# A change to a kernel

A Trainium2 kernel in Tile. Each change is traced through the code before it is run; then its result is given, and at the end why.

## The inputs

From the reference program:

~~~python
D_MODEL = 1024
BATCH = 1
SEQ = 256
DEPTH = 2
HEAD_DIM = 64
Q_BLOCK = 128
GLA_HEADS = 4
GLA_DK = 64
GLA_DV = 128
GLA_GATE_RANK = 16
GLA_GATE_TAU = 16.0
GLA_CHUNK = 64
DSA_HEADS = 8
IDX_HEADS = 8
IDX_DIM = 64
DSA_TOPK_MAX = 256
FOX_HEADS = 8
FORGET_BIAS_MEAN = 2.0
DIL_HEADS = 8
DIL_PATTERNS = ((128, 1), (512, 4), (2048, 16))
REL_BUCKETS = 32
REL_MAX_DIST = 2048
REL_HEADS = 8
D_FF = 2816
N_EXPERTS = 8
TOP_K = 2
D_FF_EXPERT = 3584
ALPHA = (2 * DEPTH) ** 0.25
BETA = (8 * DEPTH) ** -0.25
LN_EPS = 1e-5
AB_SPLITS = (GLA_HEADS * GLA_DK, GLA_HEADS * GLA_DK, GLA_HEADS * GLA_DV, GLA_HEADS * GLA_DV, GLA_GATE_RANK,
             DSA_HEADS * HEAD_DIM, DSA_HEADS * HEAD_DIM, DSA_HEADS * HEAD_DIM,
             IDX_HEADS * IDX_DIM, IDX_DIM, IDX_HEADS)
CD_SPLITS = (FOX_HEADS * HEAD_DIM, FOX_HEADS * HEAD_DIM, FOX_HEADS * HEAD_DIM, FOX_HEADS,
             DIL_HEADS * HEAD_DIM, DIL_HEADS * HEAD_DIM, DIL_HEADS * HEAD_DIM)
W_AB = sum(AB_SPLITS)
def setup_inputs(seed=0):
    out = dict(first_inputs(seed))
    for name, value in second_inputs(seed + 1).items():
        if name != "x":
            out[name + "_2"] = value
    return out
def setup_inputs(seed=0):
    import zlib
    import numpy as np
    out = dict(_drawn_inputs(seed))
    spreads = {}
    factors = {'b_gate_a': 4.054,
     'g_norm_a': 8.0,
     'b_forget': 33.664,
     'mix_norm_g_2': 5.167,
     'conv_b_2': 9.813,
     'conv_ln_g_2': 18.81,
     'conv_ln_b_2': 19.562,
     'ffn_norm_g_2': 3.972,
     'final_norm_g_2': 7.738}
    for name, (base, spread) in spreads.items():
        noise = np.random.default_rng([zlib.crc32(name.encode()), seed]).standard_normal(out[name].shape)
        drawn = base * np.exp(spread * noise) if base else spread * noise
        out[name] = jnp.asarray(drawn.astype(out[name].dtype))
    for name, factor in factors.items():
        out[name] = (out[name] * factor).astype(out[name].dtype)
    return out
~~~

## The kernel

This version passes the check below. Parts that the changes do not touch are left out, as marked.

~~~python
import math
from contextlib import ExitStack
import numpy as np
import concourse.bass as bass
import concourse.tile as tile
from concourse import mybir
from concourse._compat import with_exitstack
F32 = mybir.dt.float32
F32R = mybir.dt.float32r
BF16 = mybir.dt.bfloat16
I32 = mybir.dt.int32
U32 = mybir.dt.uint32
AF = mybir.ActivationFunctionType
ALU = mybir.AluOpType
AX = mybir.AxisListType
P = 128
D = 1024
T = 256
NEG = -1e30
ALPHA = 4.0 ** 0.25
FF = 2816
FFE = 3584
NE = 8
R_RAW = 3
N_SPLIT = 3
AHEAD = 2
NATIVE2 = ()
class Stream:
    def __init__(self, tc, raw_pool, pool, blocks, n_raw=R_RAW, n_split=N_SPLIT, ahead=AHEAD, native=()):
        self.tc, self.nc = tc, tc.nc
        self.raw_slots = [(raw_pool, "wraw")] * n_raw
        self.split_slots = [pool] * n_split
        self.blocks, self.native = blocks, native
        self.base_ahead = ahead
        self.ready, self.raws = [], []
        self.n_raw = self.n_used = 0
        self.more_raw = self.more_split = ([], 0)
        self.first = False
    def more(self, blocks, *pools):
        self.more_raw = ([(p, t) for p, t, n in pools for _ in range(n)], self.n_used + blocks)
    def wider(self, blocks, pool, n):
        self.more_split = ([pool] * n, self.n_used + blocks)
    @staticmethod
    def _slot(base, more, i):
        slots = base + more[0] if i < more[1] else base
        return slots[i % len(slots)]
    def _load(self):
        pool, tag = self._slot(self.raw_slots, self.more_raw, self.n_raw)
        raw = pool.tile([P, 2048], F32, tag=tag, name="wraw")
        for c in self._parts(self.n_raw):
            self.nc.sync.dma_start(raw[:, c], self.blocks[self.n_raw][:, c])
        self.n_raw += 1
        self.raws.append(raw)
    def _parts(self, i):
        return [slice(0, 2048)] if i else [slice(0, 1024), slice(1024, 2048)]
    def _split(self):
        nc = self.nc
        i = self.n_used + len(self.ready)
        raw = self.raws.pop(0)
        if i in self.native:
            self.ready.append((raw, None))
            return
        pool = self._slot(self.split_slots, self.more_split, i)
        wh = pool.tile([P, 2048], F32R, tag="wh", name="wh")
        wl = pool.tile([P, 2048], F32R, tag="wl", name="wl")
        for c in self._parts(i):
            nc.scalar.activation(wh[:, c], raw[:, c], AF.Copy)
            nc.vector.tensor_tensor(wl[:, c], raw[:, c], wh[:, c].bitcast(F32), op=ALU.subtract)
        self.ready.append((wh, wl))
    def take(self):
        if self.first:
            with self.tc.high_priority():
                self._fill()
        else:
            self._fill()
        self.n_used += 1
        return self.ready.pop(0)
    def _fill(self):
        n = len(self.blocks)
        deep = len(self.raw_slots)
        if self.n_used < self.more_raw[1]:
            deep = max(deep, min(deep + len(self.more_raw[0]), self.more_raw[1] - self.n_used))
        while self.n_raw < min(self.n_used + deep, n):
            self._load()
        ahead = self.base_ahead
        if self.n_used < self.more_split[1]:
            ahead += len(self.more_split[0])
        while self.n_used + len(self.ready) < min(self.n_used + 1 + ahead, self.n_raw):
            self._split()
@with_exitstack
def tile_model(ctx, tc, io, out, upto=None):
    nc = tc.nc
    cp = ctx.enter_context(tc.tile_pool(name="cp", bufs=1))
    xp = ctx.enter_context(tc.tile_pool(name="xp", bufs=6))
    rawp = ctx.enter_context(tc.tile_pool(name="rawp", bufs=R_RAW))
    wp = ctx.enter_context(tc.tile_pool(name="wp", bufs=N_SPLIT))
    sp = ctx.enter_context(tc.tile_pool(name="sp", bufs=4))
    ps = ctx.enter_context(tc.tile_pool(name="ps", bufs=1, space=bass.MemoryType.PSUM))
    def ffn_order(w1, w3, w2, n, lag=1):
        r = []
        for j in range(n):
            r += [w1[j], w3[j]]
            if j >= lag:
                r.append(w2[j - lag])
        return r + [w2[j] for j in range(n - lag, n)]
    NF, NM = FF // 256, FFE // 256
# ... lines 107 to 111 left out
    order += moe_order
    second = len(order)
    order += [io["w_in2"][i] for i in range(10)] + [io["w_out2"][i] for i in range(4)]
    order += ffn_order(io["w1_2"], io["w3_2"], io["w2_2"], NF)
    ws = Stream(tc, rawp, wp, order, native=[second + i for i in NATIVE2])
    groups = {"acc": (0, 1, 2, 3), "mm": (4, 5, 6, 7), "lg4": (0, 1, 2, 3), "lg": (2, 3), "ppt": (4, 5), "po": (6,),
              "pj": (7,), "acc0": (0, 1), "acc1": (2, 3)}
    turns = {g: 0 for g in groups}
    def bank(group, name):
        i = groups[group][turns[group] % len(groups[group])]
        turns[group] += 1
        return ps.tile([P, 512], F32, tag="bank%d" % i, name=name)
    def mmt(name="mm"):
        return bank("mm", name)
    def mm(o, l, r, start, stop):
        nc.tensor.matmul(o, l, r, start=start, stop=stop, skip_group_check=True)
    def mm3(o, lh, ll, rh, rl, start, stop):
        mm(o, lh, rh, start, False)
        mm(o, lh, rl, False, False)
        mm(o, ll, rh, False, stop)
    def split_to(oh, ol, src):
        nc.scalar.activation(oh, src, AF.Copy)
        nc.vector.tensor_tensor(ol, src, oh.bitcast(F32), op=ALU.subtract)
    def tok(tt):
        return slice(tt * P, (tt + 1) * P)
    def half(nh):
        return slice(nh * 512, (nh + 1) * 512)
    def load_const(pool, name):
        ap = io[name]
        t = pool.tile(list(ap.shape), F32, tag=name, name=name, bufs=1)
        nc.gpsimd.dma_start(t, ap)
        return t
    def bcast(pool, ap, name):
        t = pool.tile([P, D], F32, tag=name, name=name, bufs=1)
        nc.gpsimd.dma_start(t, ap.partition_broadcast(P))
        return t
    def ln_params(pool, gi):
        return bcast(pool, io["ln_g"][gi], "lng"), bcast(pool, io["ln_b"][gi], "lnb")
    def transpose_tile(src, tt, oh, ol, full=None, group="mm"):
        for kk in range(2):
            pt = bank(group, "ptr")
            for j in range(4):
                k = kk * 4 + j
                nc.tensor.transpose(pt[:, tok(j)], src[:, tok(k)], ident)
            v = pt.rearrange("p (j t) -> p j t", j=4)
            ks = slice(kk * 4, kk * 4 + 4)
            split_to(oh[:, ks, tok(tt)], ol[:, ks, tok(tt)], v)
            if full is not None:
                nc.scalar.activation(full[:, ks, tok(tt)], v, AF.Copy)
    def new_xT():
        h = xp.tile([P, 8, T], F32R, tag="b8", name="xTh")
        l = xp.tile([P, 8, T], F32R, tag="b8", name="xTl")
        return h, l
    def new_oT():
        h = xp.tile([P, 8, T], F32R, tag="b8", name="oTh")
        l = xp.tile([P, 8, T], F32R, tag="b8", name="oTl")
        return h, l
    def take8():
        return [w if w is None else w.rearrange("p (k n) -> p k n", k=8) for w in ws.take()]
    def take2():
        return [w.rearrange("p (k n) -> p k n", k=2) for w in ws.take()]
    def proj_cols(xT, full=None, group="mm"):
        wh, wl = take8()
        o = bank(group, "pc")
        for ct in range(2):
            for k in range(8):
                oc = o[:, ct * 256:(ct + 1) * 256]
                if wl is None:
                    mm(oc, wh[:, k, tok(ct)], full[:, k, :], k == 0, k == 7)
                else:
                    mm3(oc, wh[:, k, tok(ct)], wl[:, k, tok(ct)], xT[0][:, k, :], xT[1][:, k, :], k == 0, k == 7)
        return o.rearrange("p (c t) -> p c t", c=2)
    def proj_tok(xT, n=1, group="mm"):
        w_ = [take8() for _ in range(n)]
        o_ = [bank(group, "pt") for _ in range(n)]
        for tt in range(2):
            for (wh, wl), o in zip(w_, o_):
                for k in range(8):
                    mm3(o[:, tt * 256:(tt + 1) * 256], xT[0][:, k, tok(tt)], xT[1][:, k, tok(tt)],
                        wh[:, k, :], wl[:, k, :], k == 0, k == 7)
        o_ = [o.rearrange("p (c t) -> p c t", c=2) for o in o_]
        return o_ if n > 1 else o_[0]
    def proj_small(xT, w, name):
        o = mmt("psm")
        for k in range(8):
            for i, (a, b) in enumerate(((0, 0), (0, 1), (1, 1), (1, 0))):
                mm(o[:8, :T], w[a][:, k, :], xT[b][:, k, :], k == 0 and i == 0, k == 7 and i == 3)
        s_ = sp.tile([8, T], F32, tag="psm", name="psm", bufs=1)
        nc.vector.tensor_copy(s_, o[:8, :T])
        r = mmt(name)[:, :16].rearrange("p (t h) -> p t h", t=2)
        for tt in range(2):
            nc.tensor.transpose(r[:, tt, :], s_[:, tok(tt)], ident[:8, :8])
        return r
    def out_mms(acc, oT, w, k0, tt, first, last):
        for kk in range(2):
            for nh in range(2):
                mm3(acc[nh], oT[0][:, k0 + kk, tok(tt)], oT[1][:, k0 + kk, tok(tt)],
                    w[0][:, kk, half(nh)], w[1][:, kk, half(nh)], first and kk == 0, last and kk == 1)
    def new_acc(t):
        return [bank("acc%d" % t, "acc%d" % nh) for nh in range(2)]
    def rstd_of(var, eps, scale=1.0, n=1):
        v = sp.tile([P, n], F32, tag="rs_a%d" % n, name="rs_a")
        nc.gpsimd.tensor_scalar(v, var, scale, eps, op0=ALU.mult, op1=ALU.add)
        r = sp.tile([P, n], F32, tag="rs_b%d" % n, name="rs_b")
        nc.gpsimd.tensor_tensor(r, v, mhalf[:, :n], op=ALU.pow)
        return r
    def residual_ln(pool, x, acc, params, xn, tt, xT):
        with tc.high_priority():
            _residual_ln(pool, x, acc, params, xn, tt, xT)
    def _residual_ln(pool, x, acc, params, xn, tt, xT):
        g, b = params
        r = pool.tile([P, D], F32, tag="r", name="r", bufs=2)
        s2 = sp.tile([P, 2], F32, tag="s2", name="s2")
# ... lines 225 to 227 left out
        nmu = sp.tile([P, 1], F32, tag="nmu", name="nmu")
        nc.vector.scalar_tensor_tensor(nmu, s2[:, 0:1], s2[:, 1:2], mrow, op0=ALU.add, op1=ALU.mult)
        ss = sp.tile([P, 1], F32, tag="ss", name="ss")
        nc.scalar.activation(xn[:, tt], r, AF.Square, bias=nmu, scale=1.0, accum_out=ss)
        rs = rstd_of(ss, 1e-5, 1.0 / D)
        for nh in range(2):
            c = half(nh)
            nc.vector.scalar_tensor_tensor(r[:, c], r[:, c], nmu, g[:, c], op0=ALU.add, op1=ALU.mult)
            nc.vector.scalar_tensor_tensor(xn[:, tt, c], r[:, c], rs, b[:, c], op0=ALU.mult, op1=ALU.add)
        transpose_tile(xn[:, tt], tt, *xT, group="acc%d" % tt)
    def rms_tile(pool, h, g, o):
        ss = sp.tile([P, 1], F32, tag="ss", name="ss")
        nc.scalar.activation(o, h, AF.Square, accum_out=ss)
        rs = rstd_of(ss, 1e-6, 1.0 / D)
        nc.vector.scalar_tensor_tensor(o, h, rs, g, op0=ALU.mult, op1=ALU.mult)
    def ffn(fp, fr, fw, xT, n, finish):
        accs = [new_acc(0), new_acc(1)]
        ws.more(3 * n, (fr, "wraw", 4))
        ws.wider(3 * n, fw, 1)
        ws.first = False
        def silu(h1):
            s1 = fp.tile([P, 2, 256], F32, tag="s1", name="s1")
            nc.scalar.activation(s1, h1, AF.Silu)
            return s1
        def gate(s1, h3):
            a = fp.tile([P, 2, 256], F32, tag="a", name="a")
            nc.vector.tensor_tensor(a, s1, h3, op=ALU.mult)
            return a
        def turn(a):
            pt = mmt("pa")
            for ft in range(2):
                for tt in range(2):
                    nc.tensor.transpose(pt[:, tok(ft * 2 + tt)], a[:, tt, tok(ft)], ident)
            ah = fp.tile([P, 2, T], F32R, tag="ah", name="ah")
            al = fp.tile([P, 2, T], F32R, tag="al", name="al")
            split_to(ah, al, pt.rearrange("p (f t) -> p f t", f=2))
            return ah, al
        h1, h3 = proj_tok(xT, 2)
        a = gate(silu(h1), h3)
        for j in range(1, n):
            s1 = silu(proj_tok(xT))
            aT = turn(a)
            a = gate(s1, proj_tok(xT))
            w = take2()
            if j < n - 1:
                for tt in range(2):
                    out_mms(accs[tt], aT, w, 0, tt, j == 1, False)
        w1 = take2()
        out_mms(accs[0], aT, w, 0, 0, False, False)
        aT1 = turn(a)
        out_mms(accs[0], aT1, w1, 0, 0, False, True)
        finish(0, accs[0])
        out_mms(accs[1], aT, w, 0, 1, False, False)
        out_mms(accs[1], aT1, w1, 0, 1, False, True)
        finish(1, accs[1])
    def make_rows(mk, oh, table, which):
        pb = mmt("pb")
        mm(pb[:8, :384], tabs[:, table, :], oh, True, True)
        sb = mk([8, 384], "sb")
        nc.vector.tensor_copy(sb, pb[:8, :384])
        scr = tc.dram_tile([8, 384], F32, name="scr%d" % which)
        nc.gpsimd.dma_start(scr, sb)
        rows = tc.dram_tile([P, 3072], F32, name="rows%d" % which)
        nc.gpsimd.dma_start(rows, scr.rearrange("h m -> (h m)").partition_broadcast(P))
        return rows
    def load_strip(pool, rows):
        st = pool.tile([P, 8, 256], F32, tag="strip", name="strip")
        src = bass.AP(tensor=rows.tensor, offset=rows.offset + 127, ap=[[3071, P], [384, 8], [1, 256]])
        nc.gpsimd.dma_start(st, src)
        return st
    def attention(mk, mkT, qT, kT, v, strip, extra, oT, k0, lg="lg", on_act=False):
        zs = {}
        def scores(tt, q):
            S = P * (tt + 1)
            lgs = [bank(lg, "lg").rearrange("p (i s) -> p i s", i=2) for _ in range(2)]
            for i in range(2):
                hp = 2 * q + i
                for j in range(2):
                    r = slice(j * 64, j * 64 + 64)
                    mm(lgs[j][:, i, :S], qT[r, hp, tok(tt)], kT[r, hp, :S], True, extra is None)
                if extra:
                    for j in range(2):
                        l, r = extra(hp * 2 + j, tt)
                        mm(lgs[j][:, i, :S], l, r, False, True)
            zs[tt, q] = []
            for j in range(2):
                z = mk([P, 2, 256], "z")
                mx = sp.tile([P, 2], F32, tag="mx", name="mx")
                nm = sp.tile([P, 2], F32, tag="nm", name="nm")
                sm = sp.tile([P, 2], F32, tag="sm", name="sm")
                rs = sp.tile([P, 2], F32, tag="rsm", name="rsm")
                for i in range(2):
                    h = (2 * q + i) * 2 + j
                    nc.vector.tensor_tensor_reduce(z[:, i, :S], lgs[j][:, i, :S], strip(h)[:, 256 - S:], 1.0, -3e38,
                                                   op0=ALU.add, op1=ALU.max, accum_out=mx[:, i:i + 1])
                nc.vector.tensor_scalar(nm, mx, -1.0, None, op0=ALU.mult)
                for i in range(2):
                    nc.scalar.activation(z[:, i, :S], z[:, i, :S], AF.Exp, bias=nm[:, i:i + 1], scale=1.0,
                                         accum_out=sm[:, i:i + 1])
                nc.vector.reciprocal(rs, sm)
                for i in range(2):
                    if on_act:
                        nc.scalar.activation(z[:, i, :S], z[:, i, :S], AF.Copy, scale=rs[:, i:i + 1])
                    else:
                        nc.vector.tensor_scalar(z[:, i, :S], z[:, i, :S], rs[:, i:i + 1], None, op0=ALU.mult)
                zs[tt, q].append(z)
        def values(tt, q):
            pTs = []
            for z in zs.pop((tt, q)):
                pt = bank("ppt", "ppt")
                for i in range(2):
                    for st in range(tt + 1):
                        nc.tensor.transpose(pt[:, tok(i * (tt + 1) + st)], z[:, i, tok(st)], ident)
                pT = mkT([P, 4 * P], "pT")
                n = 2 * (tt + 1) * P
                nc.scalar.activation(pT[:, :n], pt[:, :n], AF.Copy)
                pTs.append(pT)
            po = bank("po", "po")[:, :T].rearrange("p (i t) -> p i t", i=2)
            for i in range(2):
                for st in range(tt + 1):
                    for j in range(2):
                        h = (2 * q + i) * 2 + j
                        mm(po[j * 64:(j + 1) * 64, i, :], v[:, st, h * 64:(h + 1) * 64],
                           pTs[j][:, tok(i * (tt + 1) + st)], st == 0, st == tt)
            c = slice(k0 + 2 * q, k0 + 2 * q + 2)
            split_to(oT[0][:, c, tok(tt)], oT[1][:, c, tok(tt)], po)
        return scores, values
    STEPS = ((0, 0), (0, 1), (1, 0), (1, 1))
    class Mix:
        def __init__(self, oT, finish):
            self.oT, self.finish = oT, finish
            self.w, self.acc = [], [None, None]
        def part(self, tt, i):
            if i == 0:
                self.acc[tt] = new_acc(tt)
            if i == len(self.w):
                self.w.append(take2())
            out_mms(self.acc[tt], self.oT, self.w[i], 2 * i, tt, i == 0, i == 3)
            if i == 3:
                self.finish(tt, self.acc[tt])
    def neg_log_sigmoid(mk, o, xin, shape):
        ab, e, u, c = [mk(shape, "ls" + n) for n in ("ab", "e", "u", "c")]
        eng = nc.vector
        nc.scalar.activation(ab, xin, AF.Abs)
        nc.scalar.activation(c, xin, AF.Copy)
        nc.scalar.activation(e, ab, AF.Exp, scale=-1.0)
        eng.tensor_tensor(ab, ab, c, op=ALU.subtract)
        eng.tensor_scalar(u, e, 1.0, None, op0=ALU.add)
        eng.tensor_scalar(c, u, -1.0, None, op0=ALU.add)
        eng.tensor_tensor(e, e, c, op=ALU.subtract)
        nc.scalar.activation(u, u, AF.Ln)
        nc.scalar.activation(c, u, AF.Exp, scale=-1.0)
# ... lines 380 to 383 left out
    def stop(name, t):
        if upto == name:
            for tt in range(2):
                nc.sync.dma_start(out[tok(tt), :], t[:, tt, :])
            return True
        return False
    x = xp.tile([P, 2, D], F32, tag="b8", name="x0")
    ident = cp.tile([P, P], F32, tag="ident", name="ident")
    with tc.high_priority():
        nc.sync.dma_start(x[:, 0], io["x"][0:P, :])
        nc.sync.dma_start(ident, io["c_ident"])
        nc.sync.dma_start(x[:, 1], io["x"][P:2 * P, :])
    mhalf = cp.tile([P, 4], F32, tag="mhalf", name="mhalf")
    nc.gpsimd.memset(mhalf, -0.5)
    mrow = cp.tile([P, 1], F32, tag="mrow", name="mrow")
    nc.gpsimd.memset(mrow, -1.0 / D)
    xT = new_xT()
    for tt in range(2):
# ... lines 402 to 405 left out
    nident = cp.tile([P, P], BF16, tag="nident", name="nident")
    nc.vector.tensor_scalar(nident, ident, NEG, None, op0=ALU.mult)
    with tc.tile_pool(name="l0", bufs=1) as lp:
        def t2(shape, name):
            return lp.tile(shape, F32, tag="t2", name=name, bufs=4)
        oT = new_oT()
        sel = lp.tile([P, 2, 256], BF16, tag="sel", name="sel")
        qT = lp.tile([P, 4, T], F32, tag="qT", name="qT")
        kT = lp.tile([P, 4, T], F32, tag="kT", name="kT")
        vb = lp.tile([P, 2, 512], F32, tag="vb", name="vb")
        with tc.tile_pool(name="gla", bufs=1) as gp:
            def g2(shape, name):
                return gp.tile(shape, F32, tag="g2", name=name, bufs=4)
# ... lines 419 to 421 left out
            gnorm = gp.tile([P, P], F32, tag="gnorm", name="gnorm")
            nc.gpsimd.dma_start(gnorm, io["g_norm"].partition_broadcast(P))
            oh = t2([33, 384], "oh")
            nc.gpsimd.dma_start(oh, io["c_oh"][:, 0, :])
            ws.first = True
            misc = proj_cols(xT)
            kiT = gp.tile([P, T], F32, tag="kiT", name="kiT")
            nc.scalar.activation(kiT, misc[:, 0, :], AF.Copy)
            gw = gp.tile([P, T], F32, tag="gw", name="gw")
            nc.gpsimd.memset(gw[0:32, :], 1.0)
            nc.vector.tensor_copy(gw[0:16, :], misc[0:16, 1, :])
            nc.vector.tensor_copy(gw[32:40, :], misc[32:40, 1, :])
            qiT = gp.tile([P, 4, T], F32, tag="qiT", name="qiT")
# ... lines 435 to 437 left out
            wi = gp.tile([P, 2, 8], F32, tag="wi", name="wi")
# ... lines 439 to 444 left out
            for tt in range(2):
                S = P * (tt + 1)
                sc = gp.tile([P, 256], F32, tag="sc", name="sc", bufs=2)
# ... lines 448 to 463 left out
                for r in range(8):
                    m8 = sp.tile([P, 8], F32, tag="m8", name="m8")
# ... lines 466 to 476 left out
            nc.scalar.activation(qaT, proj_cols(xT), AF.Copy, scale=0.125)
            nc.scalar.activation(kaT, proj_cols(xT), AF.Copy)
            va = gp.tile([P, 2, 512], F32, tag="va", name="va")
            for i in range(2):
                nc.scalar.activation(va[:, :, i * 256:(i + 1) * 256], proj_tok(xT), AF.Copy)
            sg = gp.tile([P, 2, 512], F32, tag="sg", name="sg")
            for i in range(2):
# ... lines 484 to 487 left out
            for tt in range(2):
                QK = gp.tile([P, 2, 7, P], F32, tag="QK", name="QK")
                QX = gp.tile([P, 2, P], F32, tag="QX", name="QX", bufs=2)
                E2 = gp.tile([P, 2, 8, P], F32, tag="E2", name="E2")
                for pr in range(2):
                    gt = g[:, tt, tok(pr)]
                    for hf in range(2):
                        pe = mmt("pe")
                        if hf == 0:
                            mm(pe, gt, cE[:, 0:4, :], True, True)
                        else:
                            mm(pe[:, :384], gt, cE[:, 4:7, :], True, True)
                            mm(pe[:, 384:], gt, cE[:, 7 + tt, :], True, True)
                        nc.scalar.activation(E2[:, pr, hf * 4:(hf + 1) * 4, :], pe.rearrange("p (l t) -> p l t", l=4), AF.Exp)
                for lv in range(7):
# ... lines 503 to 506 left out
                    nc.vector.tensor_tensor(ov[:, :, :, 1, :], ev[:, :, :, 1, :], qv[:, :, :, 1, :], op=ALU.mult)
                nc.vector.tensor_tensor(QX, E2[:, :, 7, :], (kaT if tt == 0 else qaT)[:, :, tok(tt)], op=ALU.mult)
                xl.append(QX)
                at = t2([P, 4, P], "AT")
                nc.gpsimd.memset(at, 0.0)
                for lp2 in range(4):
                    pas = [bank("acc", "pA").rearrange("p (l a t) -> p l a t", l=2, a=2) for _ in range(2)]
                    for l in range(2):
                        lv = lp2 * 2 + l
                        for pr in range(2):
                            for j in range(2):
                                r = slice(j * 64, j * 64 + 64)
                                if lv < 7:
                                    mm(pas[j][:, l, pr, :], QK[r, pr, lv, :], QK[r, pr, lv, :], True, True)
                                else:
                                    mm(pas[j][:, l, pr, :], kaT[r, pr, tok(tt)], qaT[r, pr, tok(tt)], True, True)
                    for j in range(2):
# ... lines 524 to 528 left out
            for i in range(2):
                nc.scalar.activation(qT[:, 2 * i:2 * i + 2, :], proj_cols(xT), AF.Copy, scale=0.125)
            cross = g2([P, 4, P], "cross")
            pxs = [mmt("pX")[:, :T].rearrange("p (a t) -> p a t", a=2) for _ in range(2)]
# ... lines 533 to 538 left out
            for tt in range(2):
# ... lines 540 to 545 left out
                ss = sp.tile([P, 4], F32, tag="ssg", name="ssg")
                o_s = g2([P, 4, P], "o_s")
                sq = g2([P, P], "sq")
                nc.scalar.activation(o_s, po.rearrange("p (h v) -> p h v", h=4), AF.Copy)
                for h in range(4):
                    nc.scalar.activation(sq, o_s[:, h, :], AF.Square, accum_out=ss[:, h:h + 1])
                rs = rstd_of(ss, 1e-5, 1.0 / P, n=4)
                for h in range(4):
                    nc.vector.scalar_tensor_tensor(o_s[:, h, :], o_s[:, h, :], rs[:, h:h + 1], sg[:, tt, tok(h)],
                                                   op0=ALU.mult, op1=ALU.mult)
                pt = mmt("pgt")
                for h in range(4):
                    nc.tensor.transpose(pt[:, tok(h)], o_s[:, h, :], ident)
                split_to(oT[0][:, 0:4, tok(tt)], oT[1][:, 0:4, tok(tt)], pt.rearrange("p (h t) -> p h t", h=4))
            for i in range(2):
                nc.scalar.activation(kT[:, 2 * i:2 * i + 2, :], proj_cols(xT), AF.Copy)
        with tc.tile_pool(name="t0", bufs=1) as tp, tc.tile_pool(name="t0w", bufs=2) as wo:
            lnp = ln_params(tp, 0)
            oh = tp.tile([33, 2, 384], F32, tag="oh", name="oh")
            nc.gpsimd.dma_start(oh, io["c_oh"][:, 1:3, :])
            ws.wider(6, wo, 2)
            xn = xp.tile([P, 2, D], F32, tag="b8", name="xn")
            xT2 = new_xT()
            scores, values = attention(t2, lambda sh, n: tp.tile(sh, F32, tag="r", name=n, bufs=2), qT, kT, vb,
                                       lambda h: strip[:, h, :], lambda h, tt: (nident, sel[:, tt, :P * (tt + 1)]), oT, 4)
            mix = Mix(oT, lambda tt, acc: residual_ln(tp, x, acc, lnp, xn, tt, xT2))
            for i in range(2):
                scores(0, i)
                nc.scalar.activation(vb[:, :, i * 256:(i + 1) * 256], proj_tok(xT, group="pj"), AF.Copy)
            values(0, 0)
            mix.part(0, 0)
# ... lines 577 to 579 left out
            scores(1, 1)
            ws.first = False
            mix.part(0, 2)
            values(1, 0)
# ... lines 584 to 588 left out
            x = xn
            rows += [make_rows(t2, oh[:, i, :], i, i + 1) for i in range(2)]
    if stop("l0mix", x):
        return
    with tc.tile_pool(name="f0", bufs=2) as fp, tc.tile_pool(name="f0r", bufs=4) as fr, tc.tile_pool(name="f0w", bufs=1) as fw:
        lnp = ln_params(fp, 1)
        xn = xp.tile([P, 2, D], F32, tag="b8", name="xn")
# ... lines 596 to 600 left out
    with tc.tile_pool(name="l1", bufs=1) as lp:
        def t2(shape, name):
            return lp.tile(shape, F32, tag="t2", name=name, bufs=6)
        strip = load_strip(lp, rows[1])
        oT = new_oT()
        ws.first = True
        with tc.tile_pool(name="fox", bufs=1) as gp:
            cF = load_const(gp, "c_F")
            bf = gp.tile([P, 8], F32, tag="bf", name="bf")
# ... lines 610 to 612 left out
            wfh = gp.tile([P, 8, 8], F32R, tag="wfh", name="wfh")
            wfl = gp.tile([P, 8, 8], F32R, tag="wfl", name="wfl")
            split_to(wfh, wfl, wfr)
            R16 = gp.tile([16, 256], F32, tag="R16", name="R16")
            L16 = gp.tile([16, 8, 256], F32, tag="L16", name="L16")
            def forget():
                pf = proj_small(xT, (wfh, wfl), "pf")
                fb = gp.tile([P, 2, 8], F32, tag="fb", name="fb")
                nc.vector.tensor_tensor(fb, pf, bf[:, None, :].to_broadcast([P, 2, 8]), op=ALU.add)
                L = gp.tile([P, 2, 2, 16], F32, tag="L", name="L")
                nc.gpsimd.memset(L, 0.0)
                neg_log_sigmoid(lambda sh, n: gp.tile(sh, F32, tag=n, name=n), L[:, :, 0, 0:8], fb, [P, 2, 8])
                nc.vector.tensor_scalar(L[:, :, 1, 8:16], L[:, :, 0, 0:8], -1.0, None, op0=ALU.mult)
                for s, o in ((0, None), (1, None)):
# ... lines 627 to 629 left out
                    if s == 0:
                        nc.vector.tensor_scalar(R16, pF[:16, :256], c16[:, 0:1], None, op0=ALU.add)
                    else:
                        for h in range(8):
                            nc.vector.tensor_scalar(L16[:, h, :], pF[:16, :256], c16[:, 1:2], c16[:, 2 + h:3 + h],
                                                    op0=ALU.add, op1=ALU.mult)
            qT = gp.tile([P, 4, T], F32, tag="qT", name="qT")
            kT = gp.tile([P, 4, T], F32, tag="kT", name="kT")
            v = gp.tile([P, 2, 512], F32, tag="v", name="v")
            qT2 = lp.tile([P, 4, T], F32, tag="qT", name="qT2")
            kT2 = lp.tile([P, 4, T], F32, tag="kT", name="kT2")
            v2 = lp.tile([P, 2, 512], F32, tag="v", name="v2")
            def cols(t, i, scale, group="mm"):
                nc.scalar.activation(t[:, 2 * i:2 * i + 2, :], proj_cols(xT, group=group), AF.Copy, scale=scale)
            for i, o in enumerate(proj_tok(xT, 2)):
                nc.scalar.activation(v[:, :, i * 256:(i + 1) * 256], o, AF.Copy)
            for i, o in enumerate(proj_tok(xT, 2)):
                nc.scalar.activation(v2[:, :, i * 256:(i + 1) * 256], o, AF.Copy)
            forget()
            for i in range(2):
# ... lines 650 to 661 left out
            values(*STEPS[3])
        with tc.tile_pool(name="t1", bufs=1) as tp, tc.tile_pool(name="t1w", bufs=2) as wo:
            lnp = ln_params(tp, 2)
            ws.wider(4, wo, 2)
            xn = xp.tile([P, 2, D], F32, tag="b8", name="xn")
            xT = new_xT()
            scores, values = attention(t2, t2, qT2, kT2, v2, lambda h: strip[:, h, :], None, oT, 4)
            mix = Mix(oT, lambda tt, acc: residual_ln(tp, x, acc, lnp, xn, tt, xT))
            scores(0, 0)
            mix.part(0, 0)
            scores(0, 1)
            values(0, 0)
            mix.part(0, 1)
            scores(1, 0)
            values(0, 1)
            ws.first = False
            mix.part(0, 2)
            scores(1, 1)
            values(1, 0)
# ... lines 681 to 687 left out
    with tc.tile_pool(name="moe", bufs=1) as mp, tc.tile_pool(name="moe2", bufs=2) as m2, ExitStack() as mctx:
# ... lines 689 to 691 left out
        wrh = mp.tile([P, 8, 8], F32R, tag="wrh", name="wrh")
        wrl = mp.tile([P, 8, 8], F32R, tag="wrl", name="wrl")
        split_to(wrh, wrl, wrr)
        pr = proj_small(xT, (wrh, wrl), "pr")
        lgt = mp.tile([P, 2, 8], F32, tag="lgt", name="lgt")
        sel = mp.tile([P, 2, 8], F32, tag="msel", name="msel")
        comb = mp.tile([P, 2, 8], F32, tag="comb", name="comb")
        for tt in range(2):
            nc.vector.tensor_copy(lgt[:, tt, :], pr[:, tt, :])
            m8 = sp.tile([P, 8], F32, tag="m8", name="m8")
            nc.vector.max(m8, lgt[:, tt, :])
            t8 = sp.tile([P, 8], F32, tag="t8", name="t8")
            nc.gpsimd.memset(t8, 3e38)
            nc.vector.tensor_copy(t8[:, 0:2], m8[:, 0:2])
            wk = sp.tile([P, 8], F32, tag="wk", name="wk")
            nc.vector.match_replace(wk, t8, lgt[:, tt, :], -3e38)
            nc.vector.tensor_scalar(sel[:, tt, :], wk, -3e38, None, op0=ALU.is_equal)
            nm = sp.tile([P, 1], F32, tag="nm1", name="nm1")
            nc.vector.tensor_scalar(nm, m8[:, 0:1], -1.0, None, op0=ALU.mult)
            ex = sp.tile([P, 8], F32, tag="ex8", name="ex8")
            nc.scalar.activation(ex, lgt[:, tt, :], AF.Exp, bias=nm, scale=1.0)
            dn = sp.tile([P, 1], F32, tag="dn", name="dn")
            nc.vector.tensor_tensor(ex, ex, sel[:, tt, :], op=ALU.mult)
            nc.vector.tensor_reduce(dn, ex, axis=AX.X, op=ALU.add)
            rd = sp.tile([P, 1], F32, tag="rd", name="rd")
# ... lines 717 to 721 left out
        mm(pq[:, 1, :], tri[:, 1, :], sel[:, 0, :], False, True)
        pos = mp.tile([P, 2, 8], F32, tag="pos", name="pos")
        off = mp.tile([P, 2, 8], F32, tag="off", name="off")
        nc.vector.tensor_scalar(off, sel, -1e4, 1e4, op0=ALU.mult, op1=ALU.add)
        nc.vector.tensor_tensor(pos, pq, off, op=ALU.add)
        xh = xp.tile([P, 2, D], F32R, tag="b8", name="xh")
        xl_ = xp.tile([P, 2, D], F32R, tag="b8", name="xl")
        y = xp.tile([P, 2, D], F32, tag="b8", name="y")
        for tt in range(2):
            split_to(xh[:, tt], xl_[:, tt], x[:, tt])
            nc.scalar.activation(y[:, tt], x[:, tt], AF.Copy, scale=ALPHA)
        def gather(e, base):
            Pm = m2.tile([P, 2, P], F32R, tag="Pm", name="Pm")
            for tt in range(2):
                nc.vector.tensor_scalar(Pm[:, tt, :], iota[:, base:base + P], pos[:, tt, e:e + 1], None, op0=ALU.is_equal)
            xg = m2.tile([P, D], F32, tag="xg", name="xg", bufs=1)
            for nh in range(2):
                pgx = mmt("pgx")
                for tt in range(2):
                    mm(pgx, Pm[:, tt, :], xh[:, tt, half(nh)], tt == 0, False)
                    mm(pgx, Pm[:, tt, :], xl_[:, tt, half(nh)], False, tt == 1)
                nc.scalar.activation(xg[:, half(nh)], pgx, AF.Copy)
            eT = (m2.tile([P, 8, P], F32R, tag="eTh", name="eTh"), m2.tile([P, 8, P], F32R, tag="eTl", name="eTl"))
            for kk in range(2):
                pgt = mmt("pgt")
                for j in range(4):
                    nc.tensor.transpose(pgt[:, tok(j)], xg[:, tok(kk * 4 + j)], ident)
                ks = slice(kk * 4, kk * 4 + 4)
                split_to(eT[0][:, ks, :], eT[1][:, ks, :], pgt.rearrange("p (j t) -> p j t", j=4))
            ppt = mmt("ppm")
            for tt in range(2):
                nc.tensor.transpose(ppt[:, tok(tt)], Pm.bitcast(F32)[:, tt, :], ident)
            PT = m2.tile([P, 2, P], F32R, tag="PT", name="PT")
            nc.vector.tensor_copy(PT, ppt[:, :T].rearrange("p (t s) -> p t s", t=2))
            return eT, PT
        def scatter(e, PT, acc):
            oh_ = m2.tile([P, 2, 512], F32R, tag="oeh", name="oeh", bufs=1)
            ol_ = m2.tile([P, 2, 512], F32R, tag="oel", name="oel", bufs=1)
            for nh in range(2):
                split_to(oh_[:, nh], ol_[:, nh], acc[nh])
            for tt in range(2):
                for nh in range(2):
                    py = mmt("py")
                    mm(py, PT[:, tt, :], oh_[:, nh], True, False)
                    mm(py, PT[:, tt, :], ol_[:, nh], False, True)
                    nc.vector.scalar_tensor_tensor(y[:, tt, half(nh)], py, comb[:, tt, e:e + 1], y[:, tt, half(nh)],
                                                   op0=ALU.mult, op1=ALU.add)
        def experts(st, base):
            eTs, accs_ = {0: gather(0, base)}, {}
            def down(e, j, aT):
                if j == 0:
                    accs_[e] = new_acc(e % 2)
                wh, wl = [w.rearrange("p (k n) -> p k n", k=2) for w in st.take()]
                for kk in range(2):
                    for nh in range(2):
                        mm3(accs_[e][nh], aT[0][:, kk, :], aT[1][:, kk, :], wh[:, kk, half(nh)], wl[:, kk, half(nh)],
                            j == 0 and kk == 0, j == NM - 1 and kk == 1)
                if j == NM - 1:
                    with tc.high_priority():
                        scatter(e, eTs.pop(e)[1], accs_.pop(e))
            def turn(a):
                pt = mmt("mpt")
                for ft in range(2):
                    nc.tensor.transpose(pt[:, tok(ft)], a[:, tok(ft)], ident)
                ah = m2.tile([P, 2, P], F32R, tag="mah", name="mah")
                al = m2.tile([P, 2, P], F32R, tag="mal", name="mal")
                split_to(ah, al, pt[:, :256].rearrange("p (f t) -> p f t", f=2))
                return ah, al
            gated, turned = None, None
            for e in range(NE):
                for j in range(NM):
                    eT, _ = eTs[e]
                    hh = mmt("hh")
                    nxt = None
                    for w in range(2):
                        wh, wl = [w_.rearrange("p (k n) -> p k n", k=8) for w_ in st.take()]
                        for k in range(8):
                            mm3(hh[:, w * 256:(w + 1) * 256], eT[0][:, k, :], eT[1][:, k, :], wh[:, k, :], wl[:, k, :],
                                k == 0, k == 7)
                        if w == 0 and gated is not None:
                            nxt = (gated[0], gated[1], turn(gated[2]))
                    s1 = m2.tile([P, 256], F32, tag="ms1", name="ms1")
                    nc.scalar.activation(s1, hh[:, :256], AF.Silu)
                    a = m2.tile([P, 256], F32, tag="ma", name="ma")
                    nc.vector.tensor_tensor(a, s1, hh[:, 256:], op=ALU.mult)
                    if turned is not None:
                        down(*turned)
                    if j == NM - 4 and e + 1 < NE:
                        eTs[e + 1] = gather(e + 1, base)
                    gated, turned = (e, j, a), nxt
            nxt = (gated[0], gated[1], turn(gated[2]))
            down(*turned)
            down(*nxt)
        pc = mmt("pcnt")[:, :8]
        mm(pc, tri[:, 1, :], sel[:, 0, :], True, False)
        mm(pc, tri[:, 1, :], sel[:, 1, :], False, True)
        cnt = mp.tile([P, 1], F32, tag="cnt", name="cnt")
        nc.vector.tensor_reduce(cnt, pc, axis=AX.X, op=ALU.max)
        cnti = mp.tile([P, 1], I32, tag="cnti", name="cnti")
        nc.vector.tensor_copy(cnti, cnt)
        with tc.tile_pool(name="moer", bufs=4) as mr:
            ws.first = False
            ws.more(3 * NE * NM, (mr, "wraw", 4), (xp, "b8", 3))
            experts(ws, 0)
        lnpool = mctx.enter_context(tc.tile_pool(name="lnm", bufs=1))
        lnp = ln_params(lnpool, 3)
        mixg = bcast(lnpool, io["mix_g"], "mixg")
        rv = nc.values_load(cnti[0:1, 0:1], min_val=0, max_val=256)
        with tc.If(rv > P):
            with tc.tile_pool(name="over", bufs=1) as op:
                experts(Stream(tc, op, op, moe_order, 1, 1, 0), P)
        x = xp.tile([P, 2, D], F32, tag="b8", name="x4")
        xT = new_xT()
        xTf = xp.tile([P, 8, T], F32, tag="b8", name="xTf") if NATIVE2 else None
        g, b = lnp
        with tc.tile_pool(name="rms1", bufs=2) as tp:
            with tc.high_priority():
                for tt in range(2):
                    st = sp.tile([P, 2, 6], F32, tag="bnst", name="bnst")
                    for nh in range(2):
                        nc.vector.bn_stats(st[:, nh, :], y[:, tt, half(nh)])
                    mv = sp.tile([P, 2], F32, tag="bnmv", name="bnmv")
                    nc.vector.bn_aggr(mv, st)
                    rs = rstd_of(mv[:, 1:2], 1e-5)
                    nc.vector.scalar_tensor_tensor(y[:, tt], y[:, tt], mv[:, 0:1], g, op0=ALU.subtract, op1=ALU.mult)
                    nc.vector.scalar_tensor_tensor(x[:, tt], y[:, tt], rs, b, op0=ALU.mult, op1=ALU.add)
                    if upto != "l1":
                        u = tp.tile([P, D], F32, tag="u", name="u")
                        rms_tile(tp, x[:, tt], mixg, u)
                        transpose_tile(u, tt, *xT, full=xTf)
    if stop("l1", x):
        return
    with tc.tile_pool(name="s1", bufs=1) as lp:
        def t2(shape, name):
            return lp.tile(shape, F32, tag="t2", name=name, bufs=6)
        cw = load_const(lp, "conv_w")
        cpar = load_const(lp, "conv_p")
        strip = load_strip(lp, rows[2])
        c512 = lp.tile([P, P], F32, tag="c512", name="c512")
        nc.gpsimd.memset(c512, 1.0 / 512.0)
        ones = lp.tile([P, P], F32, tag="ones", name="ones")
        nc.gpsimd.memset(ones, 1.0)
        oT = new_oT()
        ug = lp.tile([P, 4, 30 + T], F32, tag="ug", name="ug")
        nc.gpsimd.memset(ug[:, :, 0:30], 0.0)
        ga = lp.tile([P, 4, T], F32, tag="ga", name="ga")
        cv = lp.tile([P, 4, T], F32, tag="cv", name="cv")
        ws.first = True
        for ct in range(4):
            o = proj_cols(xT, xTf)
            nc.scalar.activation(ga[:, ct, :], o[:, 0, :], AF.Sigmoid)
            nc.vector.tensor_tensor(ug[:, ct, 30:], ga[:, ct, :], o[:, 1, :], op=ALU.mult)
        qT = lp.tile([P, 4, T], F32, tag="qT", name="qT")
        kT = lp.tile([P, 4, T], F32, tag="kT", name="kT")
        for i in range(2):
            nc.scalar.activation(qT[:, 2 * i:2 * i + 2, :], proj_cols(xT, xTf), AF.Copy, scale=0.125)
        for i in range(2):
            nc.scalar.activation(kT[:, 2 * i:2 * i + 2, :], proj_cols(xT, xTf), AF.Copy)
        v = lp.tile([P, 2, 512], F32, tag="v", name="v")
        scores, values = attention(t2, t2, qT, kT, v, lambda h: strip[:, h, :], None, oT, 0, on_act=True)
        def conv(ct):
            nc.scalar.activation(cv[:, ct, :], ug[:, ct, 0:T], AF.Identity, bias=cpar[:, 0, ct:ct + 1], scale=cw[:, ct, 0:1])
            for j in range(1, 31):
                nc.vector.scalar_tensor_tensor(cv[:, ct, :], ug[:, ct, j:j + T], cw[:, ct, j:j + 1], cv[:, ct, :],
                                               op0=ALU.mult, op1=ALU.add)
        for i, step in enumerate(STEPS):
            conv(i)
            scores(*step)
            if i < 2:
                nc.scalar.activation(v[:, :, i * 256:(i + 1) * 256], proj_tok(xT, group="pj"), AF.Copy)
            if i:
                values(*STEPS[i - 1])
        with tc.tile_pool(name="t2", bufs=1) as tp, tc.tile_pool(name="t2w", bufs=1) as wo:
            ffng = bcast(tp, io["ffn_g"], "ffng")
            ws.wider(4, wo, 1)
            xn = xp.tile([P, 2, D], F32, tag="b8", name="h1")
            xT = new_xT()
            def finish(tt, acc):
                for nh in range(2):
                    nc.vector.tensor_tensor(xn[:, tt, half(nh)], x[:, tt, half(nh)], acc[nh], op=ALU.add)
                u = tp.tile([P, D], F32, tag="u", name="u", bufs=2)
                rms_tile(tp, xn[:, tt], ffng, u)
                transpose_tile(u, tt, *xT, group="acc%d" % tt)
            mix = Mix(oT, finish)
            pmu = bank("pj", "pmu")
            for ct in range(4):
                mm(pmu[:, :T], c512, cv[:, ct, :], ct == 0, ct == 3)
            nc.vector.tensor_tensor(cv, cv, pmu[:, None, :T].to_broadcast([P, 4, T]), op=ALU.subtract)
            nc.scalar.activation(ga, cv, AF.Square)
            values(*STEPS[3])
# ... lines 912 to 916 left out
            vr = sp.tile([P, 2], F32, tag="vr", name="vr")
            nc.vector.tensor_copy(vr, pvr[:, 0:2])
            rs = rstd_of(vr, 1e-5, n=2)
            mix.part(0, 1)
            dg = lp.tile([P, 2, P], F32, tag="dg", name="dg")
            prs = bank("pj", "prs")
            for tt in range(2):
                nc.vector.tensor_scalar(dg[:, tt, :], ident, rs[:, tt:tt + 1], None, op0=ALU.mult)
                mm(prs[:, tok(tt)], ones, dg[:, tt, :], True, True)
            nc.vector.tensor_tensor(cv, cv, prs[:, None, :T].to_broadcast([P, 4, T]), op=ALU.mult)
            for ct in range(4):
                nc.scalar.activation(cv[:, ct, :], cv[:, ct, :], AF.Silu, bias=cpar[:, 2, ct:ct + 1],
                                     scale=cpar[:, 1, ct:ct + 1])
                split_to(oT[0][:, 4 + ct, :], oT[1][:, 4 + ct, :], cv[:, ct, :])
            ws.first = False
            for part in ((1, 0), (1, 1), (0, 2), (0, 3), (1, 2), (1, 3)):
                mix.part(*part)
# ... lines 934 to 936 left out
    with tc.tile_pool(name="f2", bufs=2) as fp, tc.tile_pool(name="f2r", bufs=4) as fr, tc.tile_pool(name="f2w", bufs=1) as fw:
        fing = bcast(fp, io["fin_g"], "fing")
        def last(tt, acc):
            r = fp.tile([P, D], F32, tag="r", name="r")
            for nh in range(2):
                nc.vector.tensor_tensor(r[:, half(nh)], x[:, tt, half(nh)], acc[nh], op=ALU.add)
            o = fp.tile([P, D], F32, tag="o", name="o", bufs=1)
            rms_tile(fp, r, fing, o)
            nc.sync.dma_start(out[tok(tt), :], o)
        ffn(fp, fr, fw, xT, NF, last)
def _buckets(max_dist, dist):
    f = np.float32
    d = np.maximum(dist, 1).astype(f)
    large = 16 + (np.log(d / f(16)) / f(math.log(max_dist / 16)) * f(16)).astype(np.int32)
    large = np.minimum(large, 31)
    return np.where(dist < 16, np.maximum(dist, 0), large)
def _constants():
# ... lines 954 to 960 left out
    E = np.zeros((P, 9, P), f)
    M = np.zeros((P, 8, P), f)
# ... lines 963 to 984 left out
    F = np.zeros((P, 384), f)
# ... lines 986 to 1001 left out
def _kn(w):
    n = w.shape[1] // 256
    return np.ascontiguousarray(w.reshape(8, P, n, 256).transpose(2, 1, 0, 3)).reshape(n, P, 2048)
def _k2(w):
    n = w.shape[0] // 256
    return np.ascontiguousarray(w.reshape(n, 2, P, 1024).transpose(0, 2, 1, 3)).reshape(n, P, 2048)
# ... lines 1008 to 1050 left out
def build(arrays, upto=None):
    import concourse.bacc as _bacc
    nc = _bacc.Bacc("TRN2", target_bir_lowering=False, num_devices=1)
    io = {n: nc.dram_tensor("in_" + n + "_dram", a.shape, mybir.dt.from_np(a.dtype), kind="ExternalInput").ap()
          for n, a in arrays.items()}
    out = nc.dram_tensor("out_0_dram", (T, D), F32, kind="ExternalOutput").ap()
    with tile.TileContext(nc) as tc:
        tile_model(tc, io, out, upto)
    return nc
def kernel(**inputs):
    from concourse.bass_utils import run_bass_kernel_spmd as _run
    arrays = _layout(inputs)
    nc = build(arrays)
    r = _run(nc, [{"in_" + n + "_dram": a for n, a in arrays.items()}], core_ids=[0])
    return r.results[0]["out_0_dram"].reshape(1, T, D)
~~~

## The check

Each version is built for the chip and then run in the instruction-level simulator with its race detector on. The run must end, and the outputs must be finite and agree with the reference within bounds. A version can fail by a data race, a semaphore race, a deadlock, NaN or inf, wrong values, a read of memory that it has not written, or a refusal by the build. The simulator fills memory that was never written with NaN and refuses most reads of bytes that still belong to an earlier tile. Tile gives a tile its slot at its first write; tiles of one tag take their slots in the order in which the code first writes them, while other ready work may be reordered; a deadlock over slots is found when the kernel is built. The race detector takes semaphore waits and drains, with what follows from them, as order. Queue order serves between TensorE's matmuls and transposes, except in the row-tile case below; on another engine it does not order a compute instruction's write after an earlier compute instruction's read, whatever the distance. It also counts as data races, when nothing orders them, two engines on one PSUM bank and 32-partition quadrant, reads included; two matmuls from different row tiles of one tiling mode into one bank and quadrant; and two Pool instructions in which different Q7 cores both read or both write the same 16 partitions, the cores being counted from each operand's start partition. A wait on an engine's compute instruction covers its earlier compute instructions. Most reads of SBUF or PSUM bytes last written under another tensor's name are refused, padding included.

## Change 1, to the kernel above

~~~diff
--- before.py
+++ after.py
@@ -24,7 +24,7 @@
 R_RAW = 3
 N_SPLIT = 3
 AHEAD = 2
-NATIVE2 = ()
+NATIVE2 = (0,1)
 class Stream:
     def __init__(self, tc, raw_pool, pool, blocks, n_raw=R_RAW, n_split=N_SPLIT, ahead=AHEAD, native=()):
         self.tc, self.nc = tc, tc.nc
@@ -36,6 +36,8 @@
         self.n_raw = self.n_used = 0
         self.more_raw = self.more_split = ([], 0)
         self.first = False
+        self.limit = len(blocks)
+        self.after = []
     def more(self, blocks, *pools):
         self.more_raw = ([(p, t) for p, t, n in pools for _ in range(n)], self.n_used + blocks)
     def wider(self, blocks, pool, n):
@@ -63,10 +65,21 @@
         pool = self._slot(self.split_slots, self.more_split, i)
         wh = pool.tile([P, 2048], F32R, tag="wh", name="wh")
         wl = pool.tile([P, 2048], F32R, tag="wl", name="wl")
-        for c in self._parts(i):
-            nc.scalar.activation(wh[:, c], raw[:, c], AF.Copy)
-            nc.vector.tensor_tensor(wl[:, c], raw[:, c], wh[:, c].bitcast(F32), op=ALU.subtract)
+        with ExitStack() as queued:
+            for ins in self.after:
+                queued.enter_context(self.tc.issue_after(ins.ins))
+            for c in self._parts(i):
+                nc.scalar.activation(wh[:, c], raw[:, c], AF.Copy)
+                nc.vector.tensor_tensor(wl[:, c], raw[:, c], wh[:, c].bitcast(F32), op=ALU.subtract)
         self.ready.append((wh, wl))
+    def hold(self, n=0):
+        self.limit = self.n_used + n
+    def resume(self, after=(), n=None):
+        self.after = after
+        if n is not None:
+            self.hold(n)
+            self._fill()
+        self.limit = self.n_used + n if n is not None else len(self.blocks)
     def take(self):
         if self.first:
             with self.tc.high_priority():
@@ -85,7 +98,7 @@
         ahead = self.base_ahead
         if self.n_used < self.more_split[1]:
             ahead += len(self.more_split[0])
-        while self.n_used + len(self.ready) < min(self.n_used + 1 + ahead, self.n_raw):
+        while self.n_used + len(self.ready) < min(self.n_used + 1 + ahead, self.n_raw, self.limit):
             self._split()
 @with_exitstack
 def tile_model(ctx, tc, io, out, upto=None):
@@ -131,7 +144,7 @@
         mm(o, ll, rh, False, stop)
     def split_to(oh, ol, src):
         nc.scalar.activation(oh, src, AF.Copy)
-        nc.vector.tensor_tensor(ol, src, oh.bitcast(F32), op=ALU.subtract)
+        return nc.vector.tensor_tensor(ol, src, oh.bitcast(F32), op=ALU.subtract)
     def tok(tt):
         return slice(tt * P, (tt + 1) * P)
     def half(nh):
@@ -239,7 +252,7 @@
         ss = sp.tile([P, 1], F32, tag="ss", name="ss")
         nc.scalar.activation(o, h, AF.Square, accum_out=ss)
         rs = rstd_of(ss, 1e-6, 1.0 / D)
-        nc.vector.scalar_tensor_tensor(o, h, rs, g, op0=ALU.mult, op1=ALU.mult)
+        return nc.vector.scalar_tensor_tensor(o, h, rs, g, op0=ALU.mult, op1=ALU.mult)
     def ffn(fp, fr, fw, xT, n, finish):
         accs = [new_acc(0), new_acc(1)]
         ws.more(3 * n, (fr, "wraw", 4))
@@ -668,6 +681,7 @@
             scores, values = attention(t2, t2, qT2, kT2, v2, lambda h: strip[:, h, :], None, oT, 4)
             mix = Mix(oT, lambda tt, acc: residual_ln(tp, x, acc, lnp, xn, tt, xT))
             scores(0, 0)
+            ws.hold(4)
             mix.part(0, 0)
             scores(0, 1)
             values(0, 0)
@@ -728,8 +742,9 @@
         xl_ = xp.tile([P, 2, D], F32R, tag="b8", name="xl")
         y = xp.tile([P, 2, D], F32, tag="b8", name="y")
         for tt in range(2):
-            split_to(xh[:, tt], xl_[:, tt], x[:, tt])
+            done = split_to(xh[:, tt], xl_[:, tt], x[:, tt])
             nc.scalar.activation(y[:, tt], x[:, tt], AF.Copy, scale=ALPHA)
+        ws.resume([done], 1)
         def gather(e, base):
             Pm = m2.tile([P, 2, P], F32R, tag="Pm", name="Pm")
             for tt in range(2):
@@ -822,6 +837,8 @@
         with tc.tile_pool(name="moer", bufs=4) as mr:
             ws.first = False
             ws.more(3 * NE * NM, (mr, "wraw", 4), (xp, "b8", 3))
+            ws.resume()
+            ws.limit = second
             experts(ws, 0)
         lnpool = mctx.enter_context(tc.tile_pool(name="lnm", bufs=1))
         lnp = ln_params(lnpool, 3)
@@ -847,7 +864,10 @@
                     nc.vector.scalar_tensor_tensor(x[:, tt], y[:, tt], rs, b, op0=ALU.mult, op1=ALU.add)
                     if upto != "l1":
                         u = tp.tile([P, D], F32, tag="u", name="u")
-                        rms_tile(tp, x[:, tt], mixg, u)
+                        done = rms_tile(tp, x[:, tt], mixg, u)
+                    if tt == 0:
+                        ws.resume([done])
+                        ws._fill()
                         transpose_tile(u, tt, *xT, full=xTf)
     if stop("l1", x):
         return
~~~

### Trace

1. The hunks in order.
- `NATIVE2 = (0,1)`: stream blocks `second` and `second+1` are handed out as raw F32, and `xTf` becomes a real tile (tag `b8`).
- `Stream.__init__`: new fields `limit` and `after`.
- `_split`: the ScalarE and VectorE splits run under `issue_after`. New methods `hold` and `resume`.
- `_fill`: the split loop is also bounded by `self.limit`.
- `split_to` and `rms_tile` return their last VectorE instruction.
- t1: `ws.hold(4)` after `scores(0, 0)`.
- moe: `done = split_to(...)`, then `ws.resume([done], 1)`.
- Before the experts: `ws.resume()` and `ws.limit = second`.
- rms1: `done = rms_tile(...)`, then `if tt == 0:` with `resume`, `_fill` and the existing `transpose_tile` line.

2. Native blocks. Does every consumer accept `(raw, None)`? Blocks `second+0` and `second+1` are the first two of `w_in2`, taken by `proj_cols(xT, xTf)` at ct 0 and 1. `take8` maps None to None, and `proj_cols` branches on `wl is None` to `mm(oc, wh[:, k, tok(ct)], full[:, k, :], ...)`. Both operands are F32 in SBUF, [128,128] and [128,256], with the output in half a PSUM bank. `take2` would fail on None, but it never receives these indices. The operands and routing are legal.

3. Can `hold(4)` starve `take`? Call the next block at that point k. The limit becomes k+4. `Mix.part` calls `take2` four times, for k to k+3. At the fourth take, `n_used` is k+3, and the loop may split while `n_used + len(ready)` < k+4, so block k+3 is available. `ready.pop(0)` never meets an empty list. Loads reach k+6; raws k+4 and k+5 wait unsplit in `rawp`, two of its three slots. Closed.

4. `resume([done], 1)`: `n_used` is k+4. `hold(1)` sets the limit to k+5, and `_fill` loads block k+6 and splits k+4. Its VectorE subtract is queued behind `done`, the subtract of `split_to` at tt=1. That instruction reads `x` and `xh`, neither of which depends on stream block k+4. The edge points backwards in code order, and nothing that `done` needs, its slot included, waits for that split, so it makes no cycle. The ScalarE copy is on another engine and gets no edge.

5. The experts: `resume()` clears `after`, then the limit is `second`. The count taken is 3 * 8 * 14 = 336, exactly `moe_order`, since `second = len(order)` follows directly after adding it. First trip: the limit is far away, and ahead is 2. Middle: unchanged. Last take: `n_used = second-1`, the bound is min(second+2, n_raw, second), so block `second-1` is available and popped. Raws `second` and `second+1` are loaded into `rawp`, because their indices are not below `more_raw[1] = second`; `deep` is max(3, min(10, 1)) = 3. The runtime `If` body has its own Stream with its own limit of 336 and an empty `after`. No starvation there either.

6. The `_fill` in rms1: `n_used = second`, limit = len(blocks). Block `second+2` is loaded; `second` and `second+1` go to `ready` unsplit, and `second+2` is split after `done`. Three raw slots suffice for that. The load of `second+3` in the second take gets the slot freed by splitting `second+2`, or one freed by native matmuls. None of these waits for itself. `done` stays in `ws.after` for all later splits, an older VectorE instruction each time, and nothing that it needs, its slot included, waits for one of them, so again no cycle. With `upto=None`, `done` is defined before its use.

7. Slots of `b8` (six, 8 KiB each). In rms1, `y`, `x4`, `xTh`, `xTl` and `xTf` are live, five in all. `xh`, `xl` and the three raw tiles end with the experts or the branch. Later `oTh` and `oTl` need two: one slot is spare and `y` dies after tt=1. That makes x4, xTh, xTl, xTf, oTh, oTl = 6. `h1` and the next `xT` follow when xT and xTf are dead. `xTf` is [128, 8, 256] F32 = 8192 bytes, the size of the slot. No slot deadlock is visible.

8. Who writes `xT` and `xTf`? The only writer of all three in this section is `transpose_tile(u, tt, *xT, full=xTf)`. In the kernel before, it stood under `if upto != "l1":` and ran for both tt. After the change the lines read:
`if tt == 0:` / `ws.resume([done])` / `ws._fill()` / `transpose_tile(u, tt, *xT, full=xTf)`.
The call has the indentation of the `resume` line, so it belongs to `if tt == 0:`.
Trip tt=0: kk=0 and 1 transpose eight blocks into banks, then write `oh[:, ks, tok(0)]`, `ol[:, ks, tok(0)]` and `full[:, ks, tok(0)]`: columns 0 to 127 of all eight k.
Trip tt=1: `u` is computed by `rms_tile` and nothing reads it. Columns 128 to 255 of `xTh`, `xTl` and `xTf` are written by nothing.

9. Does another line fill those columns before the first read? Between the end of rms1 and `proj_cols` in s1, the code loads constants, sets `ug`, and allocates `oT`, `ga` and `cv`. The matching `transpose_tile` calls elsewhere write other `xT` pairs. So no.

10. First read: s1, ct=0, `o = proj_cols(xT, xTf)` with block `second`, native. At k=0 it issues `mm(oc, wh[:, 0, tok(0)], full[:, 0, :], True, False)`. The moving operand covers all 256 columns of `xTf`, and columns 128 to 255 of `xTf` have no writer. All six `b8` slots were in use in moe under other names (`x`, `xT`, `xh`, `xl`, `y`, stream raws), so these bytes last belonged to another tensor. The check refuses such a read. It would happen with `xTh` and `xTl` too at ct=2, through `xT[0][:, k, :]`.

11. Could order change this? The scheduler may move ready work, but no instruction exists that writes those columns, so every schedule meets the same read. A finite wrong value or NaN would need the read to be allowed first. The PSUM banks of `transpose_tile` and `proj_cols` both come from `mm`, rotating 4 to 7, with no new sharing.

12. Weighing: the stream holds, limits, native blocks and queue edges close by their counts. The second token tile's transposes are lost, which is certain on every schedule and first met in the first matmul on `xTf`. The forecast is a refused read of bytes that this tile never wrote.

Verdict before the run: it reads memory that it has not written, or goes out of bounds (chance of passing: 2 in 100).

### Result

The version read memory that it had not written, or went out of bounds.

~~~text
RuntimeError: Attempt to read data for sbuf tensor xTf_26319 (id: 3619) accessed memory that's potentially conflicting with
  - xl_5130 (line 742, id: 585)
~~~

## Trying a fix

Steps 8 to 10 found this fault. The message names `xTf`, whose columns 128 to 255 have no writer, and the bytes last held by `xl`, one of the `b8` tiles that step 10 lists. The repair has to run `transpose_tile` for both token tiles, with `resume` and `_fill` kept to tt=0.

~~~diff
--- before.py
+++ after.py
@@ -866,7 +866,7 @@
                         u = tp.tile([P, D], F32, tag="u", name="u")
                         done = rms_tile(tp, x[:, tt], mixg, u)
-                    if tt == 0:
-                        ws.resume([done])
-                        ws._fill()
+                        if tt == 0:
+                            ws.resume([done])
+                            ws._fill()
                         transpose_tile(u, tt, *xT, full=xTf)
     if stop("l1", x):
~~~

Both trips now write their 128 columns of `xTh`, `xTl` and `xTf`, so every column that `proj_cols` reads has a writer. The `resume` and `_fill` at tt=0 stay before the transpose, with `done` defined. Risks left are a slot deadlock among the six `b8` slots or three raw slots, a cycle through `issue_after`, and the accuracy of the two native blocks, which the first fault hid. The counts of the trace close, so a pass is likely. Chance of passing: 80 in 100.

The patched version passed the check.

The run confirms that the refused read is gone and that no second fault showed in the check; the patched version was not run on a chip. The patch cures the fault: the missing half now has a writer. It adds no order and gives up no part of the change, since native blocks, holds and the tt=0 stream calls remain. With `upto="l1"` the two stream calls are skipped, a path that the check does not show being run.

## Why change 1 failed

The rule comes from the check and the message: most reads of bytes last written under another tensor's name are refused, here the matmul's read of `xTf`. In the kernel before change 1 the transpose stood under `if upto != "l1":` for both tt, and that protected both halves.

A chip would be harmed: by the code, no instruction writes those columns, so the projections would multiply stale bytes as tokens 128 to 255.

The trace in hindsight. Step 8 decided it, by reading the indentation of the call and running tt=0 and tt=1; steps 9 and 10 followed the missing half to its first read. The counts recompute: 3 * 8 * 14 = 336 blocks, `deep` = max(3, min(10, 1)) = 3, and 8192 bytes for `xTf`. The pass of the patched version, which keeps the native blocks and `xTf`, settles for the check the doubts about them in steps 2, 6 and 7, and those about `hold`, `resume`, `issue_after` and the limits in steps 3 to 6. No run met the `xTh` and `xTl` gap of step 10 by itself: the failing run stopped before it, and the patch closes it together with the gap in `xTf`.

To carry over. When an `if` is inserted just above an existing call inside a loop, check by indentation which body the call now belongs to. Then check for each trip that every column the next full-width read takes is still written.
